# A change to a kernel

A Trainium2 kernel in raw Bass. Each change is traced through the code before it is run; then its result is given, and at the end why.

## The inputs

From the reference program:

~~~python
D_MODEL = 1024
BATCH = 1
SEQ = 512
DEPTH = 2
HEAD_DIM = 64
N_HEADS_A = 8
N_HEADS_B = 8
WIDTH_A = N_HEADS_A * HEAD_DIM
WIDTH_B = N_HEADS_B * HEAD_DIM
DILATED_CONFIGS = ((128, 1), (512, 4), (2048, 16))
SEG = 128
Q_BLOCK = 128
RET_HEADS = 4
RET_QK_DIM = D_MODEL // RET_HEADS
RET_V_DIM = 2 * D_MODEL // RET_HEADS
RET_CHUNK = 128
MLP_HIDDEN = 4 * D_MODEL
RMS_EPS = 1e-6
GN_EPS = 1e-6
EVEN_IN = 3 * WIDTH_A + 3 * WIDTH_B + N_HEADS_B
ODD_IN = 6 * D_MODEL
N_EVEN = (DEPTH + 1) // 2
N_ODD = DEPTH // 2
kernel_name = "hybrid_dilated_fox_retention_trunk"
_drawn_inputs = setup_inputs
def setup_inputs(seed: int = 0) -> dict:
    key = jax.random.key(seed)
    ks = jax.random.split(key, 12)
    f32 = jnp.float32
    out_scale = (2.0 * DEPTH) ** -0.5
    def dense(k, shape, fan_in, scale=1.0):
        return jax.random.normal(k, shape, f32) * (scale * fan_in ** -0.5)
    return {
        "x": jax.random.normal(ks[0], (BATCH, SEQ, D_MODEL), f32),
        "norm_mix_g": 1.0 + 0.02 * jax.random.normal(ks[1], (DEPTH, D_MODEL), f32),
        "norm_ffn_g": 1.0 + 0.02 * jax.random.normal(ks[2], (DEPTH, D_MODEL), f32),
        "even_w_in": dense(ks[3], (N_EVEN, D_MODEL, EVEN_IN), D_MODEL),
        "even_b_f": 2.0 + 0.5 * jax.random.normal(ks[4], (N_EVEN, N_HEADS_B), f32),
        "even_w_out": dense(ks[5], (N_EVEN, WIDTH_A + WIDTH_B, D_MODEL), WIDTH_A + WIDTH_B, out_scale),
        "odd_w_in": dense(ks[6], (N_ODD, D_MODEL, ODD_IN), D_MODEL),
        "odd_w_out": dense(ks[7], (N_ODD, 2 * D_MODEL, D_MODEL), 2 * D_MODEL, out_scale),
        "ffn_w_in": dense(ks[8], (DEPTH, D_MODEL, MLP_HIDDEN), D_MODEL),
        "ffn_w_out": dense(ks[9], (DEPTH, MLP_HIDDEN, D_MODEL), MLP_HIDDEN, out_scale),
        "final_g": 1.0 + 0.02 * jax.random.normal(ks[10], (D_MODEL,), f32),
    }
def setup_inputs(seed=0):
    import zlib
    import numpy as np
    out = dict(_drawn_inputs(seed))
    spreads = {}
    factors = {'norm_mix_g': 3.677, 'norm_ffn_g': 3.289, 'final_g': 2.927}
    for name, (base, spread) in spreads.items():
        noise = np.random.default_rng([zlib.crc32(name.encode()), seed]).standard_normal(out[name].shape)
        drawn = base * np.exp(spread * noise) if base else spread * noise
        out[name] = jnp.asarray(drawn.astype(out[name].dtype))
    for name, factor in factors.items():
        out[name] = (out[name] * factor).astype(out[name].dtype)
    return out
~~~

## The kernel

This version passes the check below. Parts that the changes do not touch are left out, as marked.

~~~python
from contextlib import ExitStack
import numpy as np
import concourse.bass as bass
from concourse import mybir
F32 = mybir.dt.float32
# ... lines 6 to 11 stand in the diff
S = 512
D = 1024
TT = S // P
KT = D // P
# ... lines 16 to 31 left out
FIRST = ((A11, B11), (A12, B21), (S1, T1), (S4, B22), (S2, T2), (S3, T3), (A22, T4))
# ... lines 33 to 45 left out
for _h in range(RH):
    SECTIONS += [("qk", _h), ("vg", _h)] + ([("out", _h // 2)] if _h % 2 else [])
SECTIONS += [("mlp", s) for s in range(2 * CHUNKS, 4 * CHUNKS)]
SECTION = {section: n for n, section in enumerate(SECTIONS)}
# ... lines 50 to 52 left out
def values_of(kind, n):
    if kind == "qk":
        return (0, 1, 2, 3) if n else (0, 1)
    return VALUES[{"mlp": n % 2, "vg": 0, "out": 1}[kind]]
def loads_of(kind, n):
    return (0, 1) if kind == "qk" else (B11, B21, "B12", B22)
USES = [(*section, v) for section in SECTIONS for v in values_of(*section)]
USE = {key: n for n, key in enumerate(USES)}
PRODUCT_KEYS = [(*section, v) for section in SECTIONS if section != ("qk", 0)
                for v in (QK_VALUES if section[0] == "qk" else values_of(*section))]
PRODUCT_COUNT = {key: n for n, key in enumerate(PRODUCT_KEYS)}
SUM_COUNT = {(section, v): 16 * n + 16 for v in (T1, T2, T3, T4)
             for n, section in enumerate(x for x in SECTIONS if x != ("qk", 0) and (x != ("qk", 2) or v in (T3, T4)))}
# ... lines 66 to 138 left out
E_PANELS = [("v", 0), ("qk", 0), ("qk", 1), ("qk", 2), ("v", 1), ("qk", 3), ("out", 0), ("out", 1)]
# ... lines 140 to 195 left out
def value_order(h):
    return (3, 2, 1, 0) if h % 2 else (0, 1, 2, 3)
def trunk(nc, x_in, norm_mix_g, norm_ffn_g, even_w_in, even_b_f, even_w_out, odd_w_in, odd_w_out,
# ... lines 199 to 207 left out
    with ExitStack() as ctx:
        def sb(name, shape, dt=F32):
            return ctx.enter_context(nc.sbuf_tensor(name, shape, dt))
        def sem(name):
            return ctx.enter_context(nc.semaphore(name))
# ... lines 213 to 216 left out
        x = sb("x", [P, TT, D])
        h_at = nc.sbuf_base
        hT = [sb(f"hT_{part}", [P, KT, S], F32R) for part in ("hi", "lo")]
        arena_r_at = nc.sbuf_base
        arena_r = sb("arena_r", [P, 16, S], F32R)
        gain_at = nc.sbuf_base
        gain = sb("gain", [P, D])
        arena_at = nc.sbuf_base
        arena = sb("arena", [P, 10752])
        x_q = nc.alloc_sbuf_tensor_at("x_q", [P, TT * D], F32R, offset=x_at)
        arena_q = nc.alloc_sbuf_tensor_at("arena_q", [P, 10752], F32R, offset=arena_at)
        arena_f = nc.alloc_sbuf_tensor_at("arena_f", [P, KT * NFOX], F32, offset=arena_r_at)
        gain_q = nc.alloc_sbuf_tensor_at("gain_q", [P, D], F32R, offset=gain_at)
        v_parts = nc.alloc_sbuf_tensor_at("v_parts", [P, TT, NFOX, 3 * HD], BF16, offset=x_at)
        v_rest = [nc.alloc_sbuf_tensor_at("v_rest_a", [P, S], F32, offset=arena_r_at + 12 * S * 4),
                  nc.alloc_sbuf_tensor_at("v_rest_f", [P, S], F32, offset=arena_at + 10240 * 4)]
        first_block = nc.alloc_sbuf_tensor_at("first_block", [P, P], F32, offset=arena_r_at + 6 * S * 4)
        o_odd = nc.alloc_sbuf_tensor_at("o_odd", [P, S], F32, offset=arena_r_at + 7 * S * 4)
        parts_r = nc.alloc_sbuf_tensor_at("parts_r", [P, 20 * P], F16, offset=arena_r_at + 13 * S * 4)
        parts_f = nc.alloc_sbuf_tensor_at("parts_f", [P, 20 * P], F16, offset=arena_at + 8960 * 4)
        parts_own = [nc.alloc_sbuf_tensor_at(f"parts_own{i}", [P, 20 * P], F16, offset=h_at + i * 5120) for i in range(2)]
# ... lines 238 to 243 stand in the diff
        ident = sb("ident", [P, P])
        causal = sb("causal", [P, P])
        bias_f = sb("bias_f", [NFOX, 1])
# ... lines 247 to 262 left out
        ROWS = (slice(0, HD), slice(HD, P))
        prob = arena[:, 4096:6656].rearrange("p (s n) -> p s n", s=2)
        table = arena[:, 7936:8960].rearrange("p (s n) -> p s n", s=2)
        delta = arena[:, 8960:9472]
        lncount = arena[:, 9472:9984]
        o_sb = [arena[:, 10240:10752], o_odd[:, :]]
        gate = arena[0:NFOX, 4096:6144].rearrange("p (s n) -> p s n", s=4)
        negc = o_sb[0][0:NFOX, :]
        zeros = arena[:, 10496:10752].bitcast(BF16)
        gain_rows = arena[0:KT, 6144:6272]
        gain_cols = arena[:, 6272:6280]
        xn = arena[:, 4096:6144].rearrange("p (s n) -> p s n", s=2)
        junk = arena[:, 6656:7680]
        xn_start = h_f[:, 4096:6144].rearrange("p (s n) -> p s n", s=2)
        junk_start = arena[:, 8192:9216]
        xn_end = h_f[:, 12288:14336].rearrange("p (s n) -> p s n", s=2)
        xn_last = h_f[:, 8192:10240].rearrange("p (s n) -> p s n", s=2)
        junk_end = h_f[:, 14336:15360]
        raw = raw_tiles[:, 0:2, :].rearrange("p i (c e n) -> p (i c) e n", c=2, e=2)
        raws = [raw_tiles[:, i, :] for i in range(4)]
        hf = arena[:, 4096:8192].rearrange("p (k n) -> p k n", k=8)
        a_ring = [arena_q[:, o:o + 2048].rearrange("p (a k n) -> p a k n", a=2, k=4) for o in (8192, 0, 2048)]
        s_tmp = gain[:, :].rearrange("p (k n) -> p k n", k=4)
        LOW, HIGH = slice(0, 256), slice(256, 512)
        H_BLOCK = {A11: 0, A12: 1, A22: 3, S1: 4, S4: 5, S2: 6, S3: 7}
        H_BLOCK_A21 = 2
        def a_blocks(stage):
            first, second = hf[:, 0:4], hf[:, 4:8]
            if stage == "out":
                return {"11": y_even[:, :, LOW], "12": y_odd[:, :, LOW], "21": y_even[:, :, HIGH], "22": y_odd[:, :, HIGH]}
            if stage == "odd":
                return {i: arena[:, o:o + 1024].rearrange("p (k n) -> p k n", k=4)
# ... lines 295 to 331 left out
        qf = arena[:, 6144:8192].rearrange("p (w k n) -> p w k n", w=2, k=2)
        QK_SUMS = {h: {"X": (2, 3), "Y": 0, "Z": 1} if h == 2 else {"X": (0, 1), "Y": 2, "Z": 3} for h in range(1, RH)}
        att_parts = arena_q[:, 8192:10752].rearrange("p (a n) -> p a n", a=2)
        att_tmp = arena[:, 0:1024].rearrange("p (s n) -> p s n", s=2)
        y_sb = arena[:, 0:2048].rearrange("p (t n) -> p t n", t=TT)
        decay = (arena[:, 2048:2560], gain[:, 0:512])
        y_even = arena[:, 2048:4096].rearrange("p (k n) -> p k n", k=4)
        y_odd = arena[:, 8192:10240].rearrange("p (k n) -> p k n", k=4)
        third_tmp = arena[:, 0:1024].rearrange("p (k n) -> p k n", k=4)
        out_ring = [[arena_q[:, o:o + 1024].rearrange("p (k n) -> p k n", k=4) for o in parts]
                    for parts in ((5120, 7168), (4096, 6144), (0, 1024))]
        rv_parts = [arena_q[:, o:o + 2048].rearrange("p (t n) -> p t n", t=TT) for o in (4096, 6144)]
        rv_f = arena[:, 6144:8192].rearrange("p (t n) -> p t n", t=TT)
        ATT_OFF = (0, 512, 896, 1152)
        QK_BANK = (2, 3, 0, 1)
        oT = [arena_r[:, 0:8, :], arena_r[:, 8:16, :]]
        bank = [ctx.enter_context(nc.psum_tensor(f"bank{i}", [P, 512], F32)) for i in range(5)]
# ... lines 349 to 371 left out
        x_landed = [sem(f"x_landed{t}") for t in range(TT)]
# ... lines 373 to 467 left out
        gn_ag = sem("gn_ag")
        gn_v = sem("gn_v")
        gn_r = sem("gn_r")
# ... lines 471 to 476 stand in the diff
        third_hi = sem("third_hi")
        third_lo = sem("third_lo")
        oa_hi = sem("oa_hi")
# ... lines 480 to 484 left out
        def _(sp):
            def load_x(t):
                sp.dma_start(x[:, t, :], x_tiles[t]).then_inc(x_landed[t], 16)
            def quarter(n, c, srcs):
                if n == 0:
                    pass
                else:
                    sp.wait_ge(lo_split, 4 * n + c - 3)
                for e, src in enumerate(srcs):
                    dst = raw[:, c, e, :]
                    if len(src.shape) == 3:
                        dst = dst.rearrange("p (w n) -> p w n", w=2)
                    sp.dma_start(dst, src).then_inc(raw_landed[c], 16)
# ... lines 498 to 521 left out
            with nc.allow_non_contiguous_dma(reason="eight biases, one a partition"):
                for dst, src in ((causal[:, :], c_causal), (delta, c_delta), (lncount, c_lncount),
                                 (bias_f[:, :], even_b_f.rearrange("a f -> f a"))):
                    sp.dma_start(dst, src).then_inc(const_landed, 16)
            sp.dma_start(wf[:, :, :], w_even[:, 6 * WA:6 * WA + NFOX].rearrange("(k p) n -> p k n", p=P)
                         ).then_inc(wf_landed, 16)
            def turn_parts(h):
                for units in TURNS:
                    sp.wait_ge(p_lo, 3 * h + units[-1] + 1)
                    if units[0] == 0 and h:
                        sp.wait_ge(pv_done, {13: 12, 14: 13, 15: 14}.get(h, h))
# ... lines 533 to 551 left out
            sp.wait_ge(pv_done, NHEAD)
            for t in range(TT):
                load_x(t)
            def split_done(key, half):
                sp.wait_ge(m_lo, split_count(*key, half))
            def added_by(section, values, half):
                for value in values:
                    sp.wait_ge(t_made[value][half], SUM_COUNT[section, value])
            def tile_free(key, half):
                kind, n, part = key
                if (kind, n) == ("mlp", 0):
                    tile = load_tile(key)
                    if tile < 2:
                        sp.wait_ge(lo_split, 4 * (PAN_O - 1) + 2 * tile + half + 1)
                    else:
                        sp.wait_ge(job_done, JOB_O - 4)
# ... lines 568 to 583 left out
            def block_in(key):
# ... lines 585 to 587 left out
                for half in range(2):
                    tile_free(key, half)
                    dst = raws[tile][:, 1024 * half:1024 * half + 1024].rearrange("p (k n) -> p k n", k=2)
                    if kind == "qk":
                        r0 = 512 * k + 256 * half
                        for kk in range(2):
                            src = w_odd[r0 + P * kk:r0 + P * kk + P, 0:2 * D].rearrange("p (w n) -> p w n", w=2)
                            sp.dma_start(dst[:, kk].rearrange("p (w n) -> p w n", w=2),
                                         src[:, :, 256 * n:256 * n + 256]).then_inc(m_landed[2 * tile + half], 16)
# ... lines 597 to 601 left out
                    elif kind == "vg":
                        w, r0, c0 = w_odd, 512 * k, 2 * D + 2 * D * c + 512 * n
                    else:
# ... lines 605 to 613 stand in the diff
            sp.wait_ge(tile_scaled, 1)
            sp.dma_start(out_tiles[token_tile(4, 2)][:, 512:D], xn_last[:, 0, 512:D]).then_inc(out_saved[0], 16)
            sp.wait_ge(first_done, 1)
            sp.dma_start(out_tiles[token_tile(4, 2)][:, 0:512], xn_last[:, 0, 0:512]).then_inc(out_saved[0], 16)
            sp.wait_ge(first_done, 2)
            sp.dma_start(out_tiles[token_tile(4, TT - 1)][:, 0:512], xn_last[:, 1, 0:512]).then_inc(out_saved[1], 16)
            sp.wait_ge(out_saved[0], 16 * 3)
            sp.wait_ge(out_saved[1], 16 * 3)
        @block.tensor
        def _(pe):
            def turn_xn(norm, t, blocks=range(2)):
                if norm or t:
                    pe.wait_ge(xn_ready, 4 * norm + t + 1)
                for b in blocks:
# ... lines 628 to 634 left out
                    dst = bank[4 + 2 * (t % 2) + b]
                    for k in range(4):
                        mm = pe.transpose(dst[:, P * k:P * k + P],
                                          xn_of(norm)[:, t % 2, P * (4 * b + k):P * (4 * b + k) + P], ident[:, :])
# ... lines 639 to 749 left out
            pe.transpose(bank[0][:, 0:KT], gain_rows, ident[0:KT, 0:KT]).then_inc(gain_turned, 1)
# ... lines 751 to 758 left out
            def scores_unit(h, u):
# ... lines 760 to 765 left out
                dst = bank[2 + q % 2]
# ... lines 767 to 929 left out
            def qk_part(h, q, part, tokens, waits):
                use = USE["qk", h, part]
                first = QK_BANK[q]
                for k in range(4):
                    if waits:
                        w_ready(use, k)
                    for i, (a, b) in enumerate(PASSES):
                        stat = w_slots[use_slot(use)][:, a, k, P * q:P * q + P]
                        if tokens is None:
                            mov, dst = h_ops[:, part:part + 3:2, b, k, :], bank[first][:, :].rearrange("p (t n) -> p t n", t=2)
                        else:
                            mov, dst = h_ops[:, part + 2 * tokens, b, k, :], bank[first][:, 256 * tokens:256 * tokens + 256]
# ... lines 942 to 964 left out
            def r_qk(h):
                for i, (op, value, to) in enumerate(QK_ORDER):
                    use = USE["qk", h, i // 2]
                    for m in range(2):
# ... lines 969 to 986 left out
                        if to == "X":
                            dst = bank[QK_SUMS[h]["X"][m]][:, 0:256]
                        else:
                            dst = bank[QK_SUMS[h][to]][:, 256 * m:256 * m + 256]
                        starts = i < 3 and (to == "X" or m == 0)
                        c = 256 * (i % 2) + P * m
                        for k in range(4):
                            for n, (p, q) in enumerate(PASSES):
                                mm = pe.matmul(dst, w_slots[use_slot(use)][:, p, k, c:c + P], h_ops[:, H_BLOCK[op], q, k, :],
# ... lines 996 to 998 left out
            def r_scores(h):
                for s in range(4):
# ... lines 1001 to 1004 left out
                    n = S - P * s
                    for k in range(2):
                        for i, (a, b) in enumerate(PASSES):
                            mm = pe.matmul(bank[s % 2][:, 0:n], rq_parts[:, a, 1, k, P * s:P * s + P],
                                           rq_parts[:, b, 0, k, S - n:S],
                                           start=(k == 0 and i == 0), stop=(k == 1 and i == 2))
                    mm.then_inc(rs_done, 1)
            def value_gate(h, i, tiles=range(2)):
                op, value = FIRST[i]
                use = USE["vg", h, value]
# ... lines 1015 to 1017 left out
                for b in tiles:
                    if i == 0 and h == 0:
                        pe.wait_ge(qk_lo, b + 1)
                    elif i == 0:
                        pe.wait_ge(qk_lo, QK_LO_BASE[h] + (4 + b if h == 2 else 2))
                    elif i == 1 and h == 0:
                        pe.wait_ge(h_copied, 16)
# ... lines 1025 to 1031 stand in the diff
                        pe.wait_ge(vg_copied[1], 2 * h + b + 1)
                    elif i == 4:
                        pe.wait_ge(vg_copied[0], 2 * h + b + 1)
                    elif i > 4:
# ... lines 1036 to 1041 left out
                                           w_slots[use_slot(use)][:, q, k, :],
                                           start=(i < 3 and k == 0 and n == 0), stop=(k == 3 and n == 2),
                                           skip_group_check=True)
                    mm.then_inc(p_done, 1)
# ... lines 1046 to 1052 stand in the diff
                    for i, (a, b) in enumerate(PASSES):
# ... lines 1054 to 1066 stand in the diff
                    mm = pe.transpose(bank[4 + t][:, P * k:P * k + P], y_sb[:, t, P * k:P * k + P], ident[:, :])
                mm.then_inc(yT_done, 1)
            TURNS = {(0, 0, 0): 3, (0, 0, 6): 2, (0, 1, 3): 1, (1, 0, 2): 0}
            def out_product(p, i, t):
# ... lines 1071 to 1077 left out
                elif i == 2:
                    pe.wait_ge(y_copied, 4 * h + 4)
# ... lines 1080 to 1083 left out
                for m, (k, n) in enumerate(order):
# ... lines 1085 to 1099 left out
                    operand = h_ops[:, H_BLOCK_A21, a] if (p, i) == (1, 5) else out_ring[i % 3][a]
# ... lines 1101 to 1108 left out
            for i in range(1, 7):
                value_gate(0, i)
            for t in value_order(0):
# ... lines 1112 to 1119 stand in the diff
                for i in range(1, 7):
                    value_gate(h, i)
                for t in value_order(h):
# ... lines 1123 to 1130 left out
        def _(act):
            def split(n, c, slot, first_job=None):
# ... lines 1133 to 1135 left out
                nc.scalar.activation(panel_quarter(slot, 0, c), raw[:, c], ACT.Copy).then_inc(hi_split, 1)
# ... lines 1137 to 1152 left out
            def half_sum(t):
                act.wait_ge(p_added, added(2 * CHUNKS - 1, 5, t - 2))
                act.wait_ge(ss_ready, 16 + TT - 2)
                if t == TT - 1:
                    act.wait_ge(half_square, 1)
                    act.wait_ge(var_ready, 17)
                column = slice(4, 5) if t == 2 else slice(0, 1)
                nc.scalar.activation(junk_end[:, 512:D], x[:, token_tile(4, t), 512:D], ACT.Square,
                                     accum_out=ssum[:, column]).then_inc(half_square, 1)
            def second_half_sum():
                act.wait_ge(p_added, added(2 * CHUNKS - 1, 6, 0))
                act.wait_ge(ss_ready, 16 + TT - 2)
                nc.scalar.activation(junk_end[:, 0:512], x[:, token_tile(4, 2), 0:512], ACT.Square,
                                     accum_out=ssum[:, 2:3]).then_inc(ss_ready, 1)
            def last_square(cols):
                tile, low = token_tile(4, TT - 1), cols == LOW
                act.wait_ge(ss_ready, 16 + TT - 1)
# ... lines 1170 to 1174 left out
                done = nc.scalar.activation(junk_end[:, cols], x[:, tile, cols], ACT.Square,
                                            accum_out=ssum[:, 1:2] if low else ssum[:, TT - 1:TT])
                done.then_inc(half_square if low else ss_ready, 1)
            def scaled_half(t):
# ... lines 1179 to 1181 left out
                nc.scalar.activation(half, half, ACT.Copy, scale=rstd[:, t:t + 1]).then_inc(tile_scaled if t == 2 else last_half, 1)
            def hT_parts(norm, t, blocks=range(2)):
                for b in blocks:
                    act.wait_ge(xnT_done, 8 * norm + 2 * t + b + 1)
                    c = P * token_tile(norm, t)
                    nc.scalar.activation(hT[0][:, 4 * b:4 * b + 4, c:c + P],
                                         bank[4 + 2 * (t % 2) + b][:, :].rearrange("p (k n) -> p k n", k=4),
                                         ACT.Copy).then_inc(hT_hi, 1)
            def turned_hi(norm, t, b):
                tile = token_tile(norm, t)
                c = P * (tile % 2)
                nc.scalar.activation(h_ops[:, 2 * (tile // 2) + b, 0, :, c:c + P],
                                     bank[4 + 2 * (t % 2) + b][:, :].rearrange("p (k n) -> p k n", k=4),
                                     ACT.Copy).then_inc(hT_hi, 1)
            def h_parts(norm, t):
                for b in range(2):
                    act.wait_ge(xnT_done, 8 * norm + 2 * t + b + 1)
                    src = bank[4 + 2 * (t % 2) + b][:, :].rearrange("p (k n) -> p k n", k=4)
# ... lines 1200 to 1203 left out
                    nc.scalar.activation(f32_block(norm, t, b), src, ACT.Copy).then_inc(h_copied, 1)
            def h_sum_hi(norm, op):
                act.wait_ge(s_made, sums_of(norm) + (S1, S2, S4, S3).index(op) + 1)
                nc.scalar.activation(h_ops[:, H_BLOCK[op], 0], a_source("odd" if norm in (2, 3) else 0, op),
                                     ACT.Copy).then_inc(hs_hi, 1)
            def use_hi(key, half):
# ... lines 1210 to 1218 left out
                nc.scalar.activation(w_flat(use_slot(use), 0, half), raws[tile][:, 1024 * half:1024 * half + 1024],
                                     ACT.Copy).then_inc(m_hi, 1)
# ... lines 1221 to 1223 left out
            def qk_value_hi(n, value):
# ... lines 1225 to 1227 left out
                src = raws[tile].rearrange("p (k n) -> p k n", k=4)[:, :, cols]
                dst = w_slots[use_slot(use)][:, 0, :, 256 * (i % 2):256 * (i % 2) + 256]
                for half in range(2):
# ... lines 1231 to 1236 left out
                    if value == T4:
                        k = slice(2 * half, 2 * half + 2)
                        nc.scalar.activation(dst[:, k], src[:, k], ACT.Copy).then_inc(m_hi, 1)
                if value != T4:
                    nc.scalar.activation(dst, src, ACT.Copy).then_inc(m_hi, 1)
# ... lines 1242 to 1246 left out
            def part_copy(g, n, b):
# ... lines 1248 to 1255 left out
                nc.scalar.activation(hidden_part(j, b, tokens), pair_of(first, b), ACT.Copy).then_inc(part_copied[n], 1)
# ... lines 1257 to 1272 left out
            def operand_hi(g, i):
# ... lines 1274 to 1282 left out
                nc.scalar.activation(a_ring[a_slot(g, i)][:, 0], a_source(1, op), ACT.Copy).then_inc(a_hi, 1)
            def mlp(g):
# ... lines 1285 to 1349 left out
                else:
# ... lines 1351 to 1360 left out
                    act.dma_start(out_tiles[token_tile(4, TT - 1)][:, 512:D], xn_last[:, 1, 512:D]).then_inc(out_saved[1], 16)
# ... lines 1362 to 1387 left out
            act.dma_start(ident[:, :], c_ident).then_inc(ident_landed, 16)
# ... lines 1389 to 1404 left out
            nc.scalar.activation(wf_stack[:, :, 0:32].rearrange("p k (a n) -> p k a n", a=4),
                                 wf.rearrange("p k (a n) -> p k a n", a=1).to_broadcast([P, KT, 4, NFOX]),
                                 ACT.Copy).then_inc(wf_hi, 1)
# ... lines 1408 to 1416 left out
            def output_hi(pair):
                act.wait_ge(oT_done, pair + 1)
                nc.scalar.activation(oT[0][:, pair, :], bank[7][:, :], ACT.Copy, scale=P_SCALE ** -1).then_inc(oT_hi, 1)
            def parts_hi(g, u):
# ... lines 1421 to 1424 left out
                nc.scalar.activation(hi_of(g, u), prob[:, g % 2, o:o + n], ACT.Copy, scale=P_SCALE).then_inc(p_hi, 1)
# ... lines 1426 to 1443 left out
            def value_second(j):
                q = value_count(j) % 4
                act.wait_ge(value_rest, value_count(j) + 1)
                nc.scalar.activation(v_parts[:, q, :, 2 * HD:3 * HD], v_rest[j // 17].rearrange("p (h n) -> p h n", h=NFOX),
                                     ACT.Copy).then_inc(value_mid, 1)
            for n, (kind, i) in enumerate(E_PANELS):
                for q in range(4):
# ... lines 1451 to 1459 left out
                    if kind == "v":
# ... lines 1461 to 1465 left out
                        nc.scalar.activation(v_parts[:, q, :, HD:2 * HD], bank[e_bank(j)][:, :].rearrange("p (h n) -> p h n", h=NFOX),
                                             ACT.Copy).then_inc(aev, 1)
                    if kind == "qk":
# ... lines 1469 to 1472 left out
                        st, src = pair % 2, bank[j % 2]
# ... lines 1474 to 1485 left out
                if n == 0:
                    act.wait_ge(job_done, GATE_JOB + 1)
                    nc.scalar.activation(gate[:, 2, :], bank[GATE_JOB % 2][32:GATE_COLS, :], ACT.Copy
# ... lines 1489 to 1504 left out
            def qk_copy(h, n):
                sums, value = QK_SUMS[h], (B11, T1, T2)[n]
                if n == 1:
                    act.wait_ge(p_done, product_done(("qk", h, value)))
                    nc.scalar.activation(qf[:, 1, :, HIGH], bank[sums["Y"]][:, :].rearrange("p (k n) -> p k n", k=2),
                                         ACT.Copy).then_inc(qk_copied[1], 1)
                    return
                for m in range(2):
                    act.wait_ge(p_done, product_done(("qk", h, value), m))
                    nc.scalar.activation(qf[:, n // 2, m, LOW], bank[sums["X"][m]][:, 0:256], ACT.Copy,
                                         scale=-1.0 if n else 1.0).then_inc(qk_copied[n], 1)
            def qk_part_hi(h, part):
                act.wait_ge(qk_summed, 4 * (h - 1) + (1, 2, 4)[part])
                w, tokens = ((0, LOW), (1, LOW), (1, HIGH))[part]
                nc.scalar.activation(rq_parts[:, 0, w, :, tokens], qf[:, w, :, tokens], ACT.Copy).then_inc(qk_hi, 1)
            def qk_last_hi(h, m):
                act.wait_ge(p_done, product_done(("qk", h, T4), m))
                nc.scalar.activation(rq_parts[:, 0, 0, m, HIGH], bank[QK_SUMS[h]["X"][m]][:, 0:256], ACT.Copy).then_inc(qk_hi, 1)
# ... lines 1523 to 1527 left out
            def r_qk_hi(h, q):
                act.wait_ge(qk_done, 4 * h + q + 1)
                src = bank[QK_BANK[q]]
                nc.scalar.activation(rq_parts[:, 0, q // 2, q % 2, :], src[:, :], ACT.Copy).then_inc(qk_hi, 1)
            def r_att_hi(h, s):
                o, n = ATT_OFF[s], S - P * s
                act.wait_ge(att_prod, 4 * h + s + 1)
                nc.scalar.activation(att_parts[:, 0, o:o + n], att_tmp[:, s % 2, 0:n], ACT.Copy).then_inc(att_hi, 1)
            def r_scale(h, t):
                n = value_order(h).index(t)
                act.wait_ge(gn_r, 4 * h + n + 1)
                act.wait_ge(y_part, 4 * h + n + 1)
# ... lines 1540 to 1552 stand in the diff
                    act.wait_ge(ro_done, 4 * h + 2)
# ... lines 1554 to 1560 stand in the diff
                    act.wait_ge(y_copied, 4 * h + {A11: 0, A12: 4, A22: 2}[op])
                else:
                    act.wait_ge(os_made, 4 * p + (S1, S2, S4, S3).index(op) + 1)
                nc.scalar.activation(out_ring[i % 3][0], a_source("out", op), ACT.Copy).then_inc(oa_hi, 1)
            def third_part_hi():
                act.wait_ge(third_made, 1)
                act.wait_ge(qk_done, 4)
                nc.scalar.activation(h_ops[:, H_BLOCK_A21, 0], third_tmp, ACT.Copy).then_inc(third_hi, 1)
            def vg_copy(h, n, b):
                act.wait_ge(p_done, use_done(USE["vg", h, FIRST[(0, 2, 3)[n]][1]], b))
# ... lines 1571 to 1576 left out
                dst, first = ((rv_f[:, b, :], 2), (y_sb[:, 2 + b, :], 0), (y_sb[:, b, :], 0))[n]
                nc.scalar.activation(dst, bank[first + b][:, :], ACT.Copy).then_inc(vg_copied[n], 1)
            def r_v_hi(h, t):
                if t < 2:
                    act.wait_ge(vg_summed, 6 * h + t + 1)
                    src = rv_f[:, t, :]
                else:
                    act.wait_ge(p_done, use_done(USE["vg", h, T4], t - 2))
                    src = bank[t][:, :]
                nc.scalar.activation(rv_parts[0][:, t, :], src, ACT.Copy).then_inc(v_hi, 1)
            def gate_silu(h, t):
                act.wait_ge(vg_summed, 6 * h + 2 + t + 1)
                nc.scalar.activation(y_sb[:, t, :], y_sb[:, t, :], ACT.Silu).then_inc(g_ready, 1)
            def r_head(h):
                vg = [("vg", h, v) for _, v in FIRST]
                if h == 0:
                    h_sum_hi(2, S1)
                    use_hi_both(vg[0])
                    for q, op in enumerate((S4, S2, S3)):
                        r_qk_hi(0, q)
                        h_sum_hi(2, op)
                    r_qk_hi(0, 3)
                    use_hi_both(vg[1])
# ... lines 1600 to 1607 stand in the diff
                    qk_copy(h, 2)
# ... lines 1609 to 1624 stand in the diff
                vg_copy(h, 0, 0)
                vg_copy(h, 0, 1)
                use_hi_both(vg[3])
                r_v_hi(h, 0)
                r_v_hi(h, 1)
                use_hi(vg[4], 0)
                vg_copy(h, 1, 0)
                use_hi(vg[4], 1)
                vg_copy(h, 1, 1)
                use_hi_both(vg[5])
# ... lines 1635 to 1638 left out
                use_hi_both(vg[6])
# ... lines 1640 to 1657 left out
            def r_out(p):
# ... lines 1659 to 1661 left out
                r_scale(h, 3)
                r_scale(h, 2)
                turned_copy(h, 0)
                turned_copy(h, 1)
                r_scale(h, 1)
                out_operand_hi(p, 1)
                turned_copy(h, 2)
                r_scale(h, 0)
                turned_copy(h, 3)
# ... lines 1671 to 1693 left out
        def _(dve):
# ... lines 1695 to 1736 left out
            def joined_variance(part):
# ... lines 1738 to 1741 left out
                dve.wait_ge(ss_ready, 16 + TT - 1)
# ... lines 1743 to 1745 left out
            def last_variance(part):
# ... lines 1747 to 1753 left out
                else:
                    dve.wait_ge(ss_ready, 16 + TT)
                dve.wait_ge(sum_joined, part + 1)
                own = ssum[:, 1:2] if part == 1 else ssum[:, TT - 1:TT]
                dst, done = (ssum[:, 0:1], sum_joined) if part == 1 else (var[:, TT - 1:TT], var_ready)
# ... lines 1759 to 1890 left out
            def query_lo(j, head):
                st, src = (2 * E_PANELS[5][1] + (j - e_first_job(5)) // 2) % 2, bank[j % 2]
                own = ROWS[head]
                done = nc.vector.scalar_tensor_tensor(
# ... lines 1895 to 1930 left out
            for n, (kind, i) in enumerate(E_PANELS):
                for q in range(4):
# ... lines 1933 to 1945 left out
                    if kind == "qk":
                        pair, which = 2 * i + q // 2, (q + (n == LAST_PANEL)) % 2
                        dve.wait_ge(aev, e_aev(j))
                        st, src = pair % 2, bank[j % 2]
# ... lines 1950 to 2190 left out
            def qk_value_lo(n, value):
                i = QK_VALUES.index(value)
                use, (tile, cols) = USE["qk", n, i // 2], qk_source(n, value)
                src = raws[tile].rearrange("p (k n) -> p k n", k=4)[:, :, cols]
                hi, lo = (w_slots[use_slot(use)][:, a, :, 256 * (i % 2):256 * (i % 2) + 256] for a in range(2))
                for half in range(2):
                    k = slice(2 * half, 2 * half + 2) if value == T4 else slice(0, 4)
                    if half == 0 or value == T4:
                        dve.wait_ge(m_hi, 2 * use + i % 2 + half + 1)
                        nc.vector.tensor_tensor(lo[:, k], src[:, k], hi[:, k].bitcast(F32), ALU.subtract).then_inc(m_lo, 1)
            def qk_made_here(value):
                (to, to_cols), (of, of_cols) = qk_source(2, B11), qk_source(2, "B12" if value == T1 else B22)
                dve.wait_ge(m_lo, split_count("qk", 2, B11 if value == T1 else T1, 1))
                for half in range(2):
                    dve.wait_ge(m_landed[2 * of + half], LANDED["qk", 2, 0 if value == T1 else 1])
                    k = slice(2 * half, 2 * half + 2)
# ... lines 2207 to 2228 left out
            def r_qk_lo(h, q):
                dve.wait_ge(qk_hi, 4 * h + q + 1)
                src = bank[QK_BANK[q]]
                hi, lo = (rq_parts[:, a, q // 2, q % 2, :] for a in range(2))
                nc.vector.tensor_tensor(lo, src[:, :], hi.bitcast(F32), ALU.subtract).then_inc(qk_lo, 1)
            def att_product(h, s):
                n = S - P * s
                if s == 0:
                    dve.wait_ge(decay_landed[h % 2], 16 * (h // 2) + 16)
# ... lines 2238 to 2244 stand in the diff
                    dve.wait_ge(att_ready, 4 * h)
                dve.wait_ge(rs_done, 4 * h + s + 1)
                nc.vector.tensor_tensor(att_tmp[:, s % 2, 0:n], bank[s % 2][:, 0:n], decay[h % 2][:, 0:n],
                                        ALU.mult).then_inc(att_prod, 1)
            def att_low(h, s):
                o, n = ATT_OFF[s], S - P * s
# ... lines 2251 to 2253 left out
            def r_norm(h):
# ... lines 2255 to 2264 left out
                for t in range(4):
# ... lines 2266 to 2276 left out
                    nc.vector.scalar_tensor_tensor(out=y_sb[:, t, :], in0=bank[4 + t][:, :], scalar=gn_mv[:, t, 0:1],
                                                   in1=y_sb[:, t, :], op0=ALU.subtract,
                                                   op1=ALU.mult).then_inc(y_part, 1)
            def out_stats(h, n):
                dve.wait_ge(ro_done, 4 * h + n + 1)
                t = value_order(h)[n]
                nc.vector.bn_stats(gn_stats[:, t, :], bank[4 + t][:, :]).then_inc(gn_st, 1)
            def out_spread(h, n):
                dve.wait_ge(gn_st, 4 * h + n + 1)
                t = value_order(h)[n]
# ... lines 2287 to 2289 left out
            def out_gated(h, n):
                t = value_order(h)[n]
                dve.wait_ge(g_ready, 4 * h + 4)
                nc.vector.scalar_tensor_tensor(out=y_sb[:, t, :], in0=bank[4 + t][:, :], scalar=gn_mv[:, t, 0:1],
                                               in1=y_sb[:, t, :], op0=ALU.subtract,
                                               op1=ALU.mult).then_inc(y_part, 1)
            def out_sum(p, which):
                a, h = a_blocks("out"), 2 * p + 1
                if which == S1:
                    dve.wait_ge(y_copied, 4 * h + 2)
# ... lines 2300 to 2311 left out
            def third_sum():
                a, h = a_blocks("out"), RH - 2
                dve.wait_ge(y_copied, 4 * h + 4)
# ... lines 2315 to 2334 left out
            def vg_sum(h, n, b):
                dve.wait_ge(vg_copied[(0, 2, 1)[n]], 2 * h + b + 1)
                dve.wait_ge(p_done, use_done(USE["vg", h, FIRST[(1, 4, 5)[n]][1]], b))
# ... lines 2338 to 2340 left out
            def r_v_lo(h, t):
                dve.wait_ge(v_hi, 4 * h + t + 1)
                src = rv_f[:, t, :] if t < 2 else bank[t][:, :]
                nc.vector.tensor_tensor(rv_parts[1][:, t, :], src, rv_parts[0][:, t, :].bitcast(F32),
                                        ALU.subtract).then_inc(v_lo, 1)
            def r_head(h):
                vg = [("vg", h, v) for _, v in FIRST]
# ... lines 2348 to 2513 left out
        def _(pool):
            nc.gpsimd.memset(arena[:, 10496:10752], 0.0).then_inc(zeros_made, 1)
# ... lines 2516 to 2555 left out
            def mask(h, tb, dst=None):
                own = table[:, h % 2, P * tb:P * tb + P]
                nc.gpsimd.tensor_tensor(own if dst is None else dst, own, causal[:, :], ALU.add).then_inc(mask_made, 1)
# ... lines 2559 to 2633 left out
            def add_tile(value, half, dst, src):
                part = slice(1024 * half, 1024 * half + 1024)
                pool.dma_start(raws[dst][:, part], raws[src][:, part], accum_op=ALU.add).then_inc(t_made[value][half], 16)
# ... lines 2637 to 2702 left out
            pool.dma_start(decay[0], c_decay[:, 0, :]).then_inc(decay_landed[0], 16)
            def gn_inv_std(h):
                for n, t in enumerate(value_order(h)):
# ... lines 2706 to 2711 stand in the diff
                    pool.wait_ge(hs_lo, 8)
                    pool.dma_start(decay[1], c_decay[:, 1, :]).then_inc(decay_landed[1], 16)
                for value in (T3, T2, T4):
                    weight_sum("vg", h, value)
                if h % 2 == 0:
# ... lines 2717 to 2722 stand in the diff
                weight_sum("out", h // 2, T3)
                weight_sum("out", h // 2, T2)
                weight_sum("out", h // 2, T4)
# ... lines 2726 to 2737 left out
def constants():
    p = np.arange(P)[:, None]
    j = np.arange(S)[None, :]
    eye = np.eye(P, dtype=np.float32)
    causal = np.where(np.arange(P)[None, :] > p, NEG, 0.0).astype(np.float32)
    dist = p + (S - P) - j
# ... lines 2744 to 2751 left out
def kernel(**inputs):
# ... lines 2753 to 2760 left out
    args.append(nc.dram_tensor("out_0", (1, S, D), F32, kind="ExternalOutput").ap())
    negc_dram = nc.dram_tensor("negc_dram", (NFOX, S), F32, kind="Internal").ap()
# ... lines 2763 to 2765 left out
~~~

## The check

Each version is built for the chip and then run in the instruction-level simulator with its race detector on. The run must end, and the outputs must be finite and agree with the reference within bounds. A version can fail by a data race, a semaphore race, a deadlock, NaN or inf, wrong values, a read of memory that it has not written, or a refusal by the build. The simulator fills memory that was never written with NaN and refuses most reads of bytes that still belong to an earlier tile.

## Change 1, to the kernel above

~~~diff
--- before.py
+++ after.py
@@ -6,6 +6,7 @@
 F32R = mybir.dt.float32r
 BF16 = mybir.dt.bfloat16
 F16 = mybir.dt.float16
+U16 = mybir.dt.uint16
 ALU = mybir.AluOpType
 ACT = mybir.ActivationFunctionType
 P = 128
@@ -238,6 +239,10 @@
         turned_main = nc.alloc_sbuf_tensor_at("turned_main", [P, 20 * P], F16, offset=arena_at + 6656 * 4)
         turned_own = [nc.alloc_sbuf_tensor_at(f"turned_own{i}", [P, 20 * P], F16, offset=h_at + (2 + i) * 5120)
                       for i in range(2)]
+        y_words = nc.alloc_sbuf_tensor_at("y_words", [P, TT, 4, P, 2], U16, offset=arena_at)
+        y_planes = nc.alloc_sbuf_tensor_at("y_planes", [P, 2, 4, TT, P], U16, offset=arena_at + 2048 * 4)
+        even_words = nc.alloc_sbuf_tensor_at("even_words", [P, 4, S, 2], U16, offset=arena_at + 2048 * 4)
+        y_turned = nc.alloc_sbuf_tensor_at("y_turned", [P, 2, 4, S], U16, offset=h_at + 2 * 2048 * 4)
         w_slots.append(nc.alloc_sbuf_tensor_at("w_raw", [P, 2, 4, 512], F32R, offset=raw_at + 4 * 4096))
         h_ops = nc.alloc_sbuf_tensor_at("h_ops", [P, 8, 2, 4, 256], F32R, offset=h_at)
         h_f = nc.alloc_sbuf_tensor_at("h_f", [P, 16384], F32, offset=h_at)
@@ -471,6 +476,8 @@
         y_part = sem("y_part")
         y_ready = sem("y_ready")
         yT_done = sem("yT_done")
+        y_parted = sem("y_parted")
+        y_landed = sem("y_landed")
         y_copied = sem("y_copied")
         os_made = sem("os_made")
         third_made = sem("third_made")
@@ -605,9 +612,15 @@
                         w, r0, c0 = w_oout, 1024 * n + 512 * k, 512 * c
                     src = w[r0 + 256 * half:r0 + 256 * half + 256, c0:c0 + 512].rearrange("(k p) n -> p k n", p=P)
                     sp.dma_start(dst, src).then_inc(m_landed[2 * tile + half], 16)
+            def turn_even(h):
+                sp.wait_ge(y_parted, 8 * (h // 2) + 8)
+                sp.dma_start_transpose(y_turned.rearrange("p e k (t n) -> p (e k t) n", n=P),
+                                       y_planes.rearrange("p e k t n -> p (e k t n)")).then_inc(y_landed, 16)
             for section in SECTIONS:
                 for part in loads_of(*section):
                     block_in((*section, part))
+                if section in (("vg", 1), ("vg", 3)):
+                    turn_even(section[1] - 1)
             for t in range(2):
                 sp.wait_ge(xn_ready, 16 + 2 * t + 1)
                 sp.dma_start(out_tiles[token_tile(4, t)], xn_end[:, t, :]).then_inc(out_saved[t], 16)
@@ -1025,7 +1038,7 @@
                     elif i == 1 and h == 2:
                         pe.wait_ge(o_added, out_added(0, 2, b))
                     elif i == 1:
-                        pe.wait_ge(y_copied, 4 * (h - 1) + b + 1)
+                        pe.wait_ge(y_part, 4 * (h - 1) + b + 1)
                     elif i == 2:
                         pe.wait_ge(att_prod, 4 * h + 4)
                     elif i == 3:
@@ -1046,7 +1059,7 @@
             def r_values(h, t):
                 pe.wait_ge(att_ready, 4 * h + t + 1)
                 if h % 2 and t >= 2:
-                    pe.wait_ge(y_copied, 4 * (h - 1) + t + 1)
+                    pe.wait_ge(y_part, 4 * (h - 1) + t + 1)
                 for s in range(t + 1):
                     pe.wait_ge(v_lo, 4 * h + s + 1)
                     o = ATT_OFF[s] + P * (t - s)
@@ -1054,13 +1067,6 @@
                         mm = pe.matmul(bank[4 + t][:, :], att_parts[:, a, o:o + P], rv_parts[b][:, s, :],
                                        start=(s == 0 and i == 0), stop=(s == t and i == 2))
                 mm.then_inc(ro_done, 1)
-            def r_turn(h):
-                for k in range(4):
-                    for t in range(4):
-                        if k == 0:
-                            pe.wait_ge(y_ready, 4 * h + t + 1)
-                        mm = pe.transpose(bank[4 + k][:, P * t:P * t + P], y_sb[:, t, P * k:P * k + P], ident[:, :])
-                    mm.then_inc(yT_done, 1)
             def turn_tile(h, t):
                 pe.wait_ge(y_ready, 4 * h + 3 - t + 1)
                 for k in range(4):
@@ -1112,8 +1118,6 @@
                 r_values(0, t)
             for h in range(1, RH):
                 r_qk(h)
-                if h % 2:
-                    r_turn(h - 1)
                 value_gate(h, 0, (0,))
                 r_scores(h)
                 value_gate(h, 0, (1,))
@@ -1540,13 +1544,15 @@
                 nc.scalar.activation(y_sb[:, t, :], y_sb[:, t, :], ACT.Copy,
                                      scale=gn_rstd[:, t:t + 1]).then_inc(y_ready, 1)
             def turned_copy(h, n):
-                act.wait_ge(yT_done, 4 * h + n + 1)
-                if h % 2 == 0:
-                    dst, src = y_even[:, n, :], bank[4 + n][:, :]
-                else:
-                    t = value_order(h)[n]
-                    dst, src = y_odd[:, :, P * t:P * t + P], bank[4 + t][:, :].rearrange("p (k n) -> p k n", k=4)
+                act.wait_ge(yT_done, 4 * (h // 2) + n + 1)
+                t = value_order(h)[n]
+                dst, src = y_odd[:, :, P * t:P * t + P], bank[4 + t][:, :].rearrange("p (k n) -> p k n", k=4)
                 nc.scalar.activation(dst, src, ACT.Copy).then_inc(y_copied, 1)
+            def joined_words(h):
+                act.wait_ge(y_landed, 16 * (h // 2) + 16)
+                for e in range(2):
+                    for k in (slice(0, 2), slice(2, 4)):
+                        nc.scalar.activation(even_words[:, k, :, e], y_turned[:, e, k, :], ACT.Copy).then_inc(y_copied, 1)
             def out_operand_hi(p, i):
                 op, h = SECOND[i][0], 2 * p + 1
                 if i == 0:
@@ -1554,7 +1560,7 @@
                 elif i == 1:
                     act.wait_ge(ro_done, 4 * h + 4)
                 elif i == 2:
-                    act.wait_ge(yT_done, 4 * h + 4)
+                    act.wait_ge(yT_done, 4 * (h // 2) + 4)
                 else:
                     act.wait_ge(p_done, use_done(USE["out", p, SECOND[i - 3][1]]))
                 if op in (A11, A12, A22):
@@ -1600,8 +1606,8 @@
                 else:
                     qk_early(h)
                     if h % 2:
-                        r_scale(h - 1, 0)
-                        r_scale(h - 1, 1)
+                        for t in range(TT):
+                            r_scale(h - 1, t)
                     qk_copy(h, 1)
                     qk_value_hi(h, T3)
                     qk_part_hi(h, 0)
@@ -1609,16 +1615,12 @@
                     qk_value_hi(h, T4)
                     use_hi_both(vg[0])
                     qk_part_hi(h, 1)
-                    if h % 2:
-                        r_scale(h - 1, 2)
-                        r_scale(h - 1, 3)
                     qk_part_hi(h, 2)
                     qk_last_hi(h, 0)
                     qk_last_hi(h, 1)
                     use_hi_both(vg[1])
                     if h % 2:
-                        for n in range(4):
-                            turned_copy(h - 1, n)
+                        joined_words(h - 1)
                 for n in range(4):
                     r_att_hi(h, n)
                 use_hi_both(vg[2])
@@ -2238,7 +2240,7 @@
                 if s == 0 and h == 0:
                     dve.wait_ge(hs_lo, 8)
                 if s == 0 and h % 2:
-                    dve.wait_ge(yT_done, 4 * (h - 1) + 4)
+                    dve.wait_ge(y_parted, 8 * (h // 2) + 8)
                 if s >= 2:
                     dve.wait_ge(att_ready, 4 * h + s - 1)
                 elif h:
@@ -2706,6 +2708,12 @@
                     pool.wait_ge(gn_v, 4 * h + n + 1)
                     nc.gpsimd.tensor_tensor(gn_rstd[:, t:t + 1], gn_var[:, t:t + 1], half_neg[:, :],
                                             ALU.pow).then_inc(gn_r, 1)
+            def part_words(h, t):
+                pool.wait_ge(y_ready, 4 * h + min(t + 2, TT))
+                for e in range(2):
+                    for k in range(4):
+                        mm = nc.gpsimd.tensor_copy(y_planes[:, e, k, t, :], y_words[:, t, k, :, e])
+                    mm.then_inc(y_parted, 1)
             for h in range(RH):
                 weight_sum("vg", h, T1)
                 if h == 0:
@@ -2717,6 +2725,8 @@
                     for value in (T1, T3, T2, T4):
                         qk_weight_sum(h + 1, value)
                     gn_inv_std(h)
+                    for t in range(TT):
+                        part_words(h, t)
                     continue
                 weight_sum("out", h // 2, T1)
                 gn_inv_std(h)
~~~

### Trace

1. Hunks in order.
   - `U16` is added.
   - Four U16 views: `y_words` (arena words 0:2048), `y_planes` and `even_words` (both words 2048:4096), and `y_turned` (h_at + 16384 bytes).
   - Semaphores `y_parted` and `y_landed`.
   - SP gets `turn_even`, after the loads of ("vg",1) and ("vg",3).
   - PE: `value_gate` i == 1 and `r_values` wait on `y_part` instead of `y_copied`; `r_turn` and its call go.
   - ACT: `turned_copy` serves odd heads only, with `yT_done` renumbered; `joined_words` is new; the `out_operand_hi` i == 2 wait is renumbered; four `r_scale` calls move together.
   - DVE: `att_product` waits `y_parted` instead of `yT_done`.
   - Pool: `part_words` is new, after `gn_inv_std` of even heads.

2. Sizes. `y_words` is 4·4·128·2 = 4096 u16 = 8192 bytes, exactly `y_sb` (arena 0:2048). `y_planes` and `even_words` are also 8192 bytes, exactly `y_even` (2048:4096). One `h_ops` block is 2·4·256·4 = 8192 bytes, so `y_turned` at 16384 is exactly block 2, `H_BLOCK_A21`. No space is added.

3. Values. `y_words[:, t, k, :, e]` picks half e of column 128k+c for token tile t, with the token as partition. The source of the transpose has columns (e,k,t,c) and the destination is [P, 32, 128]. Transposing 128-column blocks puts column c on the partition and token n on the free axis at `y_turned[c, e, k, 128t+n]`. `joined_words` writes `even_words[:, k, s, e]`, which is `y_even[c, k, s]`. The removed `r_turn` put `y_sb[:, t, P*k:...]` into `bank[4 + k][:, P*t:...]`, copied to `y_even[:, k]`: the same layout. Each half is an integer up to 65535, so passage through fp32 on Pool and ACT is exact, whatever fp32 word the halves form.

4. Legality. Pool touches only SBUF, 128 partitions from dim 0, one [128,128] copy at a time. The transpose is 2-byte, has 128 partitions, writes SBUF and is issued from SP; the Trainium skill's DMA page asks for those and for 32-byte alignment. The offsets added to each base are multiples of 32; the bases themselves are not all printed. That page also warns of two transposing streams together. The only printed neighbour is SP's own `turn_parts`, much earlier on the same queue.

5. `part_words(0,t)` waits `y_ready` 2, 3, 4, 4. For an even head `r_scale` goes t = 0,1,2,3 and each adds 1, so tile 0 is final at 1, tile 1 at 2, tile 3 at 4. Head 2 waits 10, 11, 12, 12, and heads 0 and 1 have contributed 8. The +2 is only a later start. Two increments per tile make 8 per head: 8 after head 0 and 16 after head 2, equal to `8 * (h // 2) + 8` for h = 0,1 and h = 2,3.

6. Only the fourth copy of each four carries `y_parted`. Does that cover the first three? The skill gives GpSimd as per-Q7 strict FIFO, and completion requires all eight cores' writes drained. Each core's share of copy four follows its shares of the first three. No copy reads another's output, so the warning about one core reading another's partitions does not bite here.

7. Overwrite of arena 2048:4096 by `y_planes`. `decay[0]` is words 2048:2560. Its head-0 readers, `att_product(0, s)`, precede `ro_done`, `y_part` and `y_ready` in the dependency chain. For head 2, `att_product(2,0)` waits `decay_landed[0]` at 32, a reload over `y_even`. The reload's own guard is left out; the reads of `y_even` for p = 0 belong to `r_out(0)`, before head 2's scaling on ACT. `joined_words` then overwrites the planes only after `y_landed`, hence after the transpose has read them.

8. Overwrite of `h_ops` block 2 by `y_turned`. Who reads it? `qk_part` reads blocks 0 and 2 or 1 and 3, in head 0 only. `H_BLOCK`, used by `r_qk`, lists 0,1,3..7. PE finishes `qk_part` before `r_values(0,·)`, which precede `y_ready`. `third_part_hi` writes block 2 too; `third_made` follows `y_copied` 12, which is the end of `joined_words(2)`, so the turned words have been read. The second transpose follows `y_ready` of head 2, issued by ACT after `joined_words(0)`.

9. `y_sb` reuse. `att_tmp` is arena 0:1024. `att_product(1,0)` waits `y_parted` 8, all Pool reads of head 0; head 3 waits 16. ACT's `vg_copy` into `y_sb` comes after `joined_words`, whose `y_landed` rests on the same count. Closed.

10. PSUM. With no turn into banks 4 to 7, the last reader of `bank[4 + t]` for an even head is the `scalar_tensor_tensor` of `r_norm` that adds `y_part`, in t order. `r_values(1,2)` waits 3 and `(1,3)` waits 4, matching banks 6 and 7. `value_gate(1,1)` with b = 0,1 waits 1 and 2, matching banks 4 and 5; its destination line is left out, but the old wait counted copies of banks 4 and 5 in the same order.

11. Counts. `y_copied`: `joined_words` adds 2·2 = 4 and odd heads still add 4, so 4h bases hold (`4 * h + {A11: 0, ...}` with h = 1 needs 4 for A11). `yT_done`: only `turn_tile` adds, 4 per odd head; h = 1 gives 1..4 and h = 3 gives 5..8, matching `4 * (h // 2) + n + 1` and `4 * (h // 2) + 4`. Printed waits are all renumbered; a wait in the left-out lines cannot be checked.

12. Can it deadlock? ACT in `r_head(1)` runs `r_scale(0,0..3)` before `qk_value_hi(1,T3)`. They need `gn_r` 1..4 and `y_part` 1..4. Pool issues `gn_inv_std(0)` before `part_words(0)`; tiles 0 and 1 already stood at this ACT position, so Pool's earlier `qk_weight_sum` calls cannot need that T3 split. The remaining two tiles come from the same `r_norm` and `gn_inv_std` loops; some lines of the former are left out, but PE's `r_values(0,3)` precedes `r_qk(1)`. Pool's `part_words` then needs only ACT's scaling, already passed.

13. SP reaches `turn_even(0)` after all four vg-1 loads. Does one of those depend on something behind `joined_words(0)`? Two of the four tiles were last used by qk 1, the other two by vg 0. ACT's T3 and T4 splits precede `joined_words`, and `use_hi_both(vg[0])`, `vg[1]` already need two of these loads. The detailed `tile_free` branches are left out. DVE's att work waits `y_parted`, not `y_landed`, so it is free earlier. The ("out",0) loads behind the transpose are not needed by head 1's ACT work before it.

14. Semaphore waits. `y_landed` gets 16 per transpose; the second is issued only after `y_parted` 16, which follows ACT passing its wait for 16. No two DMAs share a pending count.

15. Weighing: layout, counts, reuse and banks all close. The riskiest access is the transpose into `h_ops` block 2, closed by `sp.wait_ge(y_parted, 8 * (h // 2) + 8)`, which head 0's `qk_part` precedes. Residual risk lies in left-out waits and the builder's handling of the u16 transpose. The forecast is a pass.

Verdict before the run: it passes the check (chance of passing: 77 in 100).

### Result

The version read memory that it had not written, or went out of bounds.

~~~text
RuntimeError: Attempt to read data for sbuf tensor y_words_65 (id: 32) accessed memory that's potentially conflicting with
  - arena (line 211, 
~~~

## Trying a fix

The message, cut after `arena (line 211,`, refuses a read through tensor `y_words_65` because its bytes conflict with `arena`. The only reader of `y_words` is the `tensor_copy` in `part_words`. Its 8192 bytes are arena words 0:2048, and `r_scale` last wrote them through `y_sb`, a view of `arena`. Nothing ever writes through `y_words`, since `alloc_sbuf_tensor_at` made a separate tensor there. No semaphore is missing; the diff line that allocates `y_words` set this off. The same slip waits at `even_words`: `joined_words` writes it, while later reads go through `y_even`, again `arena`. A repair can give both the identity of `arena` with a u16 type, as `zeros` does with `bitcast(BF16)`. `y_planes` and `y_turned` are written and read under their own names and can stay. Another wait would leave the identity mismatch.

~~~diff
--- before.py
+++ after.py
@@ -240,7 +240,7 @@
         turned_own = [nc.alloc_sbuf_tensor_at(f"turned_own{i}", [P, 20 * P], F16, offset=h_at + (2 + i) * 5120)
                       for i in range(2)]
-        y_words = nc.alloc_sbuf_tensor_at("y_words", [P, TT, 4, P, 2], U16, offset=arena_at)
+        y_words = arena[:, 0:2048].bitcast(U16).rearrange("p (t k n e) -> p t k n e", t=TT, k=4, e=2)
         y_planes = nc.alloc_sbuf_tensor_at("y_planes", [P, 2, 4, TT, P], U16, offset=arena_at + 2048 * 4)
-        even_words = nc.alloc_sbuf_tensor_at("even_words", [P, 4, S, 2], U16, offset=arena_at + 2048 * 4)
+        even_words = arena[:, 2048:4096].bitcast(U16).rearrange("p (k n e) -> p k n e", k=4, e=2)
         y_turned = nc.alloc_sbuf_tensor_at("y_turned", [P, 2, 4, S], U16, offset=h_at + 2 * 2048 * 4)
         w_slots.append(nc.alloc_sbuf_tensor_at("w_raw", [P, 2, 4, 512], F32R, offset=raw_at + 4 * 4096))
~~~

Both views keep their addresses, shapes and indices: 2048 words give 4096 halves, split 4·4·128·2 and 4·512·2. Reads of `y_sb` data and of `y_even` then use the tensor that wrote them. No space or count changes. The remaining risk is a second fault behind the first: the transpose into `y_turned`, a guard in left-out lines that still counts the old `yT_done`, or the halves written over `y_planes`. A pass is somewhat likelier than not. Chance of passing: 66 in 100.

The patched version passed the check.

The run confirms that the two `bitcast(U16)` views end the refusal and that no other fault shows in the check, though the patched version was not run on a chip. Addresses, instructions and waits stay as they were, so the patch only quiets the check on the same program; it adds no order and gives up no part of the change. The `even_words` line was not tested alone.

## Why change 1 failed

The rule comes from the stated check: most reads must go through the tensor that last wrote the bytes, and a shared address does not make two names interchangeable. Before the change `r_turn` read `y_sb` and `turned_copy` wrote `y_even`, the views that the other code uses. By that code, a chip reads the same bytes under either name. Only the checker objects to this pair.

The trace in hindsight. The gap opens at step 2. Its sizes are right: `y_words` covers "exactly `y_sb` (arena 0:2048)". But it closed on the size. Matching addresses were taken as enough, and no step asked under which tensor the bytes were written. Step 5 looked at when tiles were ready, and step 9 at when their bytes could be overwritten.

The existing style was a clue: `r_v_lo` reads `rv_parts[0][:, t, :].bitcast(F32)`, staying on `arena_q`, which wrote it, although `arena` covers the same bytes. The patched version follows that style.

Step 3 likewise accepted `even_words[:, k, s, e]` as `y_even[c, k, s]` by layout alone, without asking about the names. Step 15 is false where it says that reuse closes and forecasts a pass. It named the transpose into block 2 as the riskiest access, but the failure came before it, at its input copies. The recounted semaphore values in steps 5 and 11 hold.

To carry over. When a change adds a separately allocated tensor over live SBUF bytes, check for every read that the bytes were last written under that same tensor; to reinterpret data written elsewhere, use a `bitcast` view of the tensor that wrote it.
